# Block of gated convolution, three-branch attention, output projection and gated MLP

A Trainium2 kernel in raw Bass, and a series of changes to it. Each change is traced through the code, then its result is given.

The kernel normalises 1024 rows in two halves and projects them. It mixes a convolution with an attention of compressed, selected and windowed branches, projects the result, and ends with a gated MLP and a final norm. Weights pass through two slots: SP loads `wraw`, the scalar engine makes the high part `whi`, Pool makes the low part `wlo`, and the tensor engine multiplies with both; `w_hi`, `w_lo` and `w_used` count these steps. Attention runs over 16 units of `BEATS` beats, with scores computed a unit ahead of the transposes and value products. In the output and down projections a column tile is copied by the scalar engine (`y_sb`), turned by the tensor engine (`y_tr`) and added into `res` by the vector engine (`y_add`). Semaphore counts order all work between the engines.

## The inputs

The reference program's inputs, by name, type and shape:

~~~text
x: float32 [1, 1024, 1024]
norm1_g: float32 [1, 1024]
w_in: float32 [1, 1024, 2840]
conv_w: float32 [1, 3, 512]
k_cmp_pos: float32 [1, 32, 64]
k_cmp_w1: float32 [1, 2048, 256]
k_cmp_w2: float32 [1, 256, 64]
v_cmp_pos: float32 [1, 32, 64]
v_cmp_w1: float32 [1, 2048, 256]
v_cmp_w2: float32 [1, 256, 64]
gn_conv_g: float32 [1, 512]
gn_nsa_g: float32 [1, 512]
w_out: float32 [1, 1024, 1024]
norm2_g: float32 [1, 1024]
w_gate: float32 [1, 1024, 2816]
w_up: float32 [1, 1024, 2816]
w_down: float32 [1, 2816, 1024]
norm_f_g: float32 [1024]
~~~

## The kernel

This version passes the check below. Parts that the changes do not touch are left out, as marked.

~~~python
from contextlib import ExitStack
import concourse.bass as bass
from concourse import mybir
P = 128
SEQ, DM = 1024, 1024
NT = SEQ // P
KD = DM // P
HALVES, HT = 2, NT // 2
HN = HT * P
CONV = 512
CT = CONV // P
NH, HD, NKV, GQA = 8, 64, 2, 4
CMP_BLOCK, CMP_STRIDE, CMP_HID = 32, 16, 256
NC = (SEQ - CMP_BLOCK) // CMP_STRIDE + 1
NB = NKV * NC
LP = CMP_BLOCK // 2
SEL_BLOCK, SEL_TOP = 64, 16
assert SEQ // SEL_BLOCK <= SEL_TOP
WIN_T = 4
WINDOW = WIN_T * P
DFF = 2816
FT = DFF // P
EPS = 1e-6
NBR = 3
NGATE = NH * NBR
D_IN = 3 * CONV + NH * HD + 6 * NKV * HD + NGATE
Q0 = 3 * CONV
KC0, VC0, KS0, VS0, KW0, VW0 = (Q0 + NH * HD + P * n for n in range(6))
QT = NH * HD // P
FIRST_COLS = [Q0 + P * t for t in range(QT)] + [KS0, KW0, VS0, VW0, KC0, VC0]
N_FIRST = len(FIRST_COLS)
N_IN = N_FIRST + 3 * CT + 1
GATE0 = P - NGATE
ACT_EV = N_FIRST + CT + 1
DVE_EV = N_FIRST + 2 * CT
PIECES = [(0, 8), (8, 8), (16, FT - 16)]
NPC = len(PIECES)
CMP_PC = 4
CMP_PE = {(0, 0): N_FIRST + 3, (0, 1): N_FIRST + 4, (0, 2): N_FIRST + 7, (0, 3): N_FIRST + 8,
          (1, 0): N_IN - 3, (1, 1): N_IN - 2, (1, 2): N_IN - 1, (1, 3): N_IN - 1}
CMP_SP = {N_FIRST: [0], N_FIRST + 1: [1], N_FIRST + 6: [2], N_FIRST + 7: [3], N_FIRST + 10: [4],
          N_FIRST + 11: [5], N_IN - 1: [6, 7]}
W_BACK = HALVES * N_IN
N_OUT = HALVES * KD
N_FFN = 2 * FT + NPC * KD
W_END = W_BACK + N_OUT + HALVES * N_FFN
MASKED = -1.0e38
CMP, SEL, WIN = range(NBR)
FLOOR = -1.0e30
SLOTS = 8
UNITS = NT * NKV
SLOT_COLS = SEQ + WINDOW + P + HD
KiB = 1024
def key_tiles(i):
    j0 = max(0, i - WIN_T)
    sel = [(0, j, P * j) for j in range(i + 1)]
    win = [(1, j, P * (i + 1) + P * (j - j0)) for j in range(j0, i + 1)]
    return sel + win + [(2, 0, P * (i + 1) + P * (i + 1 - j0))]
KTS = [key_tiles(u // NKV) for u in range(UNITS)]
KT_BASE = [sum(len(k) for k in KTS[:u]) for u in range(UNITS + 1)]
ITEMS = 2 * GQA
N_ITEMS = ITEMS * UNITS
BEATS = ITEMS + 1
N_KT = KT_BASE[UNITS]
LAG = 2
GROUP_END = [KT_BASE[u] + max(q for q, (b, _, _) in enumerate(KTS[u]) if b == br)
             for u in range(UNITS) for br in range(NBR)]
GROUP_START = [0] + [e + 1 for e in GROUP_END[:-1]]
def slot_of(n):
    return (n + GQA) % SLOTS
def beat_tiles(u, b):
    n = len(KTS[u])
    return range(KT_BASE[u] + n * b // BEATS, KT_BASE[u] + n * (b + 1) // BEATS)
def unit_of(kt):
    return max(u for u in range(UNITS) if KT_BASE[u] <= kt)
def rows_of(kt):
    u = unit_of(kt)
    return NC if KTS[u][kt - KT_BASE[u]][0] == 2 else P
def groups_ending(kt):
    return [g for g in range(NBR * UNITS) if GROUP_END[g] == kt]
def hymba_block(nc, x, norm1_g, w_in, conv_w, k_cmp_pos, k_cmp_w1, k_cmp_w2, v_cmp_pos, v_cmp_w1,
                v_cmp_w2, gn_conv_g, gn_nsa_g, w_out, norm2_g, w_gate, w_up, w_down, norm_f_g, out):
    f32, f32r = mybir.dt.float32, mybir.dt.float32r
    ALU = mybir.AluOpType
    ACT = mybir.ActivationFunctionType
# ... lines 86 to 99 left out
    with ctx:
# ... lines 101 to 108 left out
        def sem(name):
            return ctx.enter_context(nc.semaphore(name))
        place = [0]
        def small(name, shape, dt=f32):
            size = 4
            for n in shape[1:]:
                size *= n
            t = at(name, place[0], shape, dt)
            place[0] += (size + 31) // 32 * 32
            assert place[0] <= 8 * KiB, place[0]
            return t
        ident = small("ident", [P, P])
        fold = small("fold", [P, HD])
        ones = small("ones", [P, P])
        ssq = small("ssq", [P, NT])
        rms = small("rms", [P, NT])
        inv = small("inv", [P, NT])
        gconv = small("gconv", [P, CT])
        taps = small("taps", [P, 3, CT])
        gates = small("gates", [P, NT, NGATE])
        carry = small("carry", [P, CT, 2])
        pos = small("pos", [P, 2, LP])
        w2d = small("w2d", [P, 2, 2, 2 * HD])
        qscale = small("qscale", [P, QT])
        kcc = small("kcc", [P, 2, NKV, NC + 1], f32r)
        vcc = small("vcc", [P, NKV, 2 * HD], f32r)
        nmax = small("nmax", [P, SLOTS, NBR])
        rsum = small("rsum", [P, SLOTS, NBR])
        rsafe = small("rsafe", [P, SLOTS, NBR])
        rinv = small("rinv", [P, SLOTS, NBR])
# ... lines 139 to 196 left out
        psum = ctx.enter_context(nc.psum_tensor("psum", [P, 8, 512], f32))
# ... lines 198 to 261 left out
        cm_lo = sem("cm_lo")
        y_sb = sem("y_sb")
        y_tr = sem("y_tr")
        y_add = sem("y_add")
        sil = sem("sil")
        glu = sem("glu")
        g_hi = sem("g_hi")
        g_lo = sem("g_lo")
        fin = sem("fin")
        stored = sem("stored")
        block = ctx.enter_context(nc.Block())
        def raw(ap):
            return ap.bitcast(f32)
        def slot(w):
            return w % 2
        def w_of(hf, stage):
            return W_BACK + {"out": KD * hf, "glu": N_OUT + N_FFN * hf, "down": N_OUT + N_FFN * hf + 2 * FT}[stage]
        @block.sync
        def _(sp):
            def load_w(w, par, src, cols=1024):
                sp.wait_ge(w_lo, w - 1)
                sp.dma_start(wraw[:, par, 0:cols].rearrange("p (k m) -> p k m", m=src.shape[2]), src)\
                    .then_inc(w_in_sem[par], 16)
            def cols_of(k):
                if k < N_FIRST:
                    return FIRST_COLS[k]
                if k == N_IN - 1:
                    return D_IN - P
                c, n = divmod(k - N_FIRST, 3)
                return P * c + (CONV, 2 * CONV, 0)[n]
            def store(hf):
                for t in range(HT):
                    sp.wait_ge(fin, HT * hf + t + 1)
                    sp.dma_start(out_t[:, HT * hf + t, :], res[hf][:, t, :]).then_inc(stored, 16)
            for t in range(HT):
                sp.dma_start(xin[0][:, t, :], x_t[:, t, :]).then_inc(x_in[t], 16)
                if t == 0:
                    sp.dma_start(g1b[:, :], norm1_g[0].partition_broadcast(P)).then_inc(g1_in, 16)
            for w in range(2):
                sp.dma_start(wraw[:, w, :].rearrange("p (k m) -> p k m", m=P),
                             w_in_k[:, :, cols_of(w):cols_of(w) + P]).then_inc(w_in_sem[w], 16)
            sp.dma_start(xin[1][:, :, :], x_t[:, HT:NT, :]).then_inc(x_in[HT], 16)
# ... lines 304 to 311 left out
            def stage_out(hf, k):
# ... lines 313 to 320 left out
                elif k in (8, 9):
# ... lines 322 to 324 left out
                    for g in range(NKV):
# ... lines 326 to 328 left out
                        sp.dma_start(kcs[HD:P, n, g, tok - 1 + skip:tok - 1 + HN], src[:, skip:HN])\
                            .then_inc(kc_out[n], 16)
            def stack_k(hf, brs):
                cols = slice(HN * hf, HN * (hf + 1))
                for br in brs:
                    for g in range(NKV):
                        for d in range(2):
                            sp.dma_start(raw(ks[HD * d:HD * (d + 1), br, :, g, cols]),
                                         raw(kT[HD * g:HD * (g + 1), br, :, cols])).then_inc(ks_out[hf], 16)
            def load_w1(j):
                n, pc = divmod(j, CMP_PC)
                if j >= 2:
                    sp.wait_ge(w1_used, j - 1)
                sp.dma_start(w1[:, j % 2, :].rearrange("p (k m) -> p k m", m=CMP_HID),
                             w1_k[n][:, 4 * pc:4 * pc + 4, :]).then_inc(w1_in[j % 2], 16)
            for hf in range(HALVES):
                for k in range(N_IN):
                    w = N_IN * hf + k
                    if w >= 2:
                        load_w(w, slot(w), w_in_k[:, :, cols_of(k):cols_of(k) + P])
                    if k >= 2:
                        stage_out(hf, k - 2)
                    if hf and k in CMP_SP:
                        if k == N_FIRST:
                            sp.wait_ge(x_n, NT)
                            sp.wait_ge(c_ss, CT)
                        for j in CMP_SP[k]:
                            if j < 6:
                                load_w1(j)
            sp.wait_ge(w_used, W_BACK)
            stack_k(0, (0,))
            for j in CMP_SP[N_IN - 1]:
                load_w1(j)
            stack_k(0, (1,))
            stack_k(1, (0, 1))
            def out_tile(m):
                w = W_BACK + m
                c = P * (m % KD)
                load_w(w, slot(w), w_out_k[:, :, c:c + P])
            sp.wait_ge(pt, KT_BASE[UNITS - 1])
            for m in range(2):
                out_tile(m)
            sp.wait_ge(sel_read, UNITS * GQA)
            sp.wait_ge(wc_read, UNITS * GQA)
            sp.dma_start(gnsa[:, :], gn_nsa_g[0].partition_broadcast(P)).then_inc(gn_in, 16)
            sp.dma_start(res[0][:, 0:2, :], x_t[:, 0:2, :]).then_inc(res_in[0], 16)
            for m in range(2, 4):
                out_tile(m)
            sp.wait_ge(o_done, UNITS)
            sp.dma_start(res[0][:, 2:HT, :], x_t[:, 2:HT, :]).then_inc(res_in[0], 16)
            for m in range(4, 4 + HT):
                out_tile(m)
            sp.wait_ge(s_n, NT)
            for t in range(HT):
                out_tile(4 + HT + t)
                sp.dma_start(res[1][:, t, :], x_t[:, HT + t, :]).then_inc(res_in[1], 16)
            sp.wait_ge(cm_lo, HALVES * CT)
            sp.dma_start(g2[:, :], norm2_g[0].partition_broadcast(P)).then_inc(g2_in, 16)
            sp.dma_start(gf[:, :], norm_f_g.partition_broadcast(P)).then_inc(g2_in, 16)
            for m in range(4 + 2 * HT, N_OUT):
                out_tile(m)
# ... lines 390 to 406 left out
        def _(pool):
            def w_lo_of(w, par, cols=1024):
                pool.wait_ge(w_hi, w + 1)
                pool.tensor_tensor(wlo[:, par, 0:cols], wraw[:, par, 0:cols], raw(whi[:, par, 0:cols]),
                                   ALU.subtract).then_inc(w_lo, 1)
# ... lines 412 to 462 left out
            def conv_lo(hf, c):
                pool.wait_ge(cm_hi, CT * hf + c + 1)
                pool.tensor_tensor(mlo[:, hf, c, :], convT[:, c, HN * hf:HN * (hf + 1)], raw(mhi[:, hf, c, :]),
                                   ALU.subtract).then_inc(cm_lo, 1)
            for u in range(UNITS):
# ... lines 468 to 474 left out
                pool.wait_ge(o_part, NBR * (u + 1))
                pool.tensor_tensor(o, parts[:, u % 2, 2, :], parts[:, u % 2, 0, :], ALU.add).then_inc(pool_own, 1)
                pool.wait_ge(pool_own, 8 + u)
                pool.tensor_tensor(o, o, parts[:, u % 2, 1, :], ALU.add).then_inc(o_done, 1)
            for m in range(2, KD):
                w_lo_of(W_BACK + m, slot(W_BACK + m))
# ... lines 481 to 489 left out
                with pool.Fori(0, 2 * FT, 2) as k:
                    for d in range(2):
                        w_lo_of(k + (w0 + d), slot(w0 + d))
                w0 = w_of(hf, "down")
                with pool.Fori(0, KD // 2) as mm:
                    for e in range(2):
                        for n, (_, nk) in enumerate(PIECES):
                            d = NPC * e + n
                            w_lo_of(mm * (2 * NPC) + (w0 + d), slot(w0 + d), nk * P)
        @block.scalar
        def _(act):
            def w_hi_of(w, par, pairs, cols=1024):
                act.wait_ge(w_in_sem[par], pairs * 16)
                act.activation(whi[:, par, 0:cols], wraw[:, par, 0:cols], ACT.Copy).then_inc(w_hi, 1)
            def next_w(w, pairs, cols=1024, par=None):
                act.wait_ge(w_used, w - 1)
                w_hi_of(w, slot(w) if par is None else par, pairs, cols)
            def norm_tile(t):
                act.wait_ge(x_in[t], 16)
                if t:
                    act.wait_ge(x_sq, 2 * t)
                act.activation(junk1[:, :], xin[0][:, t, :], ACT.Square, accum_out=ssq[:, t:t + 1])\
                    .then_inc(x_sq, 1)
                act.wait_ge(x_ms, 2 * t + 1)
                act.activation(rms[:, t:t + 1], ssq[:, t:t + 1], ACT.Sqrt).then_inc(x_sq, 1)
            def norm_hi(n):
                t = n % HT
                for b in range(2):
                    act.wait_ge(tr, 2 * n + b + 1)
                    act.activation(uhi[:, 4 * b:4 * b + 4, P * t:P * (t + 1)],
                                   psum[:, 2 * (n % 2) + b, :].rearrange("p (k m) -> p k m", m=P),
                                   ACT.Copy).then_inc(tr_hi, 1)
            def second_norm(k):
                if k in (1, 2):
                    if k == 1:
                        act.wait_ge(x_in[HT], 16)
                    for t in (2 * k - 2, 2 * k - 1):
                        if t:
                            act.wait_ge(x2_sq, t)
                        act.activation(junk1[:, :], xin[1][:, t, :], ACT.Square,
                                       accum_out=ssq[:, HT + t:HT + t + 1]).then_inc(x2_sq, 1)
                if k == 3:
                    act.wait_ge(x2_ms, 1)
                    act.activation(rms[:, HT:NT], ssq[:, HT:NT], ACT.Sqrt).then_inc(x2_sq, 1)
            def v_hi(hf):
                for br in range(2):
                    act.wait_ge(vt, 3 * hf + br + 1)
                    act.activation(vs[:, br, HT * hf:HT * (hf + 1), :, 0:HD],
                                   psum[:, 6 + br, :].rearrange("p (t g d) -> p t g d", t=HT, g=NKV),
                                   ACT.Copy).then_inc(vt_hi, 1)
            def gate_exp(hf):
                act.wait_ge(vt, 3 * hf + 3)
                act.activation(gates[:, HT * hf:HT * (hf + 1), :],
                               psum[:, 6, :].rearrange("p (t m) -> p t m", m=P)[:, :, GATE0:P],
                               ACT.Exp, scale=-1.0).then_inc(gexp, 1)
            def conv_square(hf, c):
                n = CT * hf + c
# ... lines 547 to 550 left out
            def conv_root(hf):
                act.wait_ge(c_ms, hf + 1)
                act.activation(crms[hf][:, :], crms[hf][:, :], ACT.Sqrt).then_inc(c_rt, 1)
            def evacuate(hf, k):
                w, tok, bank = N_IN * hf + k, HN * hf, 4 + k % 2
                if k < QT:
# ... lines 557 to 560 left out
                    act.activation(qstage[:, k % 2, 0, :], psum[:, bank, :], ACT.Copy,
                                   scale=qscale[:, k:k + 1]).then_inc(act_ev, 1)
                elif k < QT + 2:
                    act.wait_ge(w_used, w + 1)
                    act.activation(kT[:, k - QT, 0, tok:tok + HN], psum[:, bank, :], ACT.Copy).then_inc(act_ev, 1)
                elif k < N_FIRST:
                    act.wait_ge(w_used, w + 1)
                    dst = vraw if k < QT + 4 else kcraw
                    if hf and k >= QT + 4:
                        act.wait_ge(kc_out[k % 2], 64)
                    act.activation(dst[0:HD, k % 2, :], psum[0:HD, bank, :], ACT.Copy).then_inc(act_ev, 1)
                elif k == N_IN - 1:
                    act.wait_ge(w_used, w + 1)
                    act.activation(graw[:, :], psum[:, bank, :], ACT.Copy).then_inc(act_ev, 1)
                elif (k - N_FIRST) % 3 == 0:
                    c = (k - N_FIRST) // 3
                    act.wait_ge(w_used, w + 1)
                    act.wait_ge(dve_ev, DVE_EV * hf + N_FIRST + 2 * c)
                    act.activation(ccs[:, :], psum[:, bank, :], ACT.Copy).then_inc(act_ev, 1)
            def hidden(n):
                act.wait_ge(w1_used, CMP_PC * (n + 1))
                act.activation(hid[0:NB, 0, :], psum[0:NB, n, 0:CMP_HID], ACT.Copy).then_inc(h0, 1)
                act.wait_ge(h1, n + 1)
                act.activation(hid[0:NB, 2, :], hid[0:NB, 1, :], ACT.Tanh, scale=(2 / 3.141592653589793) ** 0.5)\
                    .then_inc(h2, 1)
            def hidden_turned(n):
                act.wait_ge(h4, n + 1)
                act.activation(hidT[:, :, :], psum[:, n, CMP_HID:CMP_HID + 2 * NB].rearrange("p (t m) -> p t m", t=2),
                               ACT.Copy, scale=0.5).then_inc(h5, 1)
            def compressed_hi(n):
                act.wait_ge(m2, n + 1)
                if n == 0:
                    act.activation(kcc[:, 0, :, 0:NC], psum[:, 0, 0:NB].rearrange("p (g m) -> p g m", g=NKV),
                                   ACT.Copy).then_inc(cc_hi, 1)
                else:
                    act.activation(vcc[0:NC, :, 0:HD], psum[0:NC, 1, 0:P].rearrange("p (g d) -> p g d", g=NKV),
                                   ACT.Copy).then_inc(cc_hi, 1)
            act.wait_ge(consts, CONSTS_FIRST)
            act.activation(rms[:, 0:1], ones[:, 0:1], ACT.Sqrt)
            for t in range(HT):
                norm_tile(t)
                if t == 1:
                    act.wait_ge(own, NH)
                if t:
                    norm_hi(t - 1)
                if t == 2:
                    w_hi_of(0, 0, 1)
            norm_hi(HT - 1)
# ... lines 609 to 639 left out
            def exp_item(m):
                n, wc = divmod(m, 2)
                i, s = n // GQA // NKV, slot_of(n)
                n_sel, n_win = P * (i + 1), P * min(i + 1, WIN_T + 1)
                act.wait_ge(wc_read if wc else sel_read, n + 1)
                cols = ((WIN, n_sel, n_win), (CMP, n_sel + n_win, NC)) if wc else ((SEL, 0, n_sel),)
                for br, c0, cn in cols:
# ... lines 647 to 649 left out
            def outputs(g):
                act.wait_ge(pv, GROUP_END[g] + 1)
                act.activation(osb[:, g % 2, :], psum[:, 6 + g % 2, :], ACT.Copy).then_inc(o_sb, 1)
# ... lines 653 to 661 left out
            def square(k, src, col, junk):
                if k:
                    act.wait_ge(s_sq, k)
                act.activation(junk, src, ACT.Square, accum_out=ssq[:, col:col + 1]).then_inc(s_sq, 1)
            def root(ms, c0, c1):
                act.wait_ge(s_ms, ms)
                act.activation(rms[:, c0:c1], ssq[:, c0:c1], ACT.Sqrt).then_inc(s_sq, 1)
            def conv_hi(hf, c):
                act.wait_ge(c_done, CT * hf + c + 1)
                act.activation(mhi[:, hf, c, :], convT[:, c, HN * hf:HN * (hf + 1)], ACT.Copy).then_inc(cm_hi, 1)
# ... lines 672 to 676 left out
            def beside_last(b):
                if b == 0:
                    root(1, 0, NT - 1)
                    act.wait_ge(qk_wc, UNITS * GQA)
                if 1 <= b <= CT:
                    conv_hi(0, b - 1)
                if 3 <= b < 3 + HT:
                    nsa_hi(b - 3)
                if b in (7, 8):
                    w = W_BACK + b - 7
                    next_w(w, w // 2 + 1)
# ... lines 688 to 704 left out
            def copy_y(n, par, bank):
                act.wait_ge(y_tr, n - 1)
                act.activation(yT[:, par, :], psum[:, bank, :], ACT.Copy).then_inc(y_sb, 1)
            def h_square(k, src, t):
                square(sq_base(k) + t, src[:, t, :], HT * (k % 2) + t, nrm[:, 1, :])
            def h_root(k):
                c0 = HT * (k % 2)
                root(ms_base(k) + 1, c0, c0 + HT)
            def h_hi(hf, t):
                for b in range(2):
                    act.wait_ge(tr, tr_h(hf) + 2 * t + b + 1)
                    act.activation(vhi[:, 4 * b:4 * b + 4, P * t:P * (t + 1)],
                                   psum[:, 2 * (t % 2) + b, :].rearrange("p (k m) -> p k m", m=P),
                                   ACT.Copy).then_inc(tr_hi, 1)
# ... lines 719 to 752 left out
            for hf in range(HALVES):
                w0, f0 = w_of(hf, "glu"), FT * hf
                def silu_of(f, par):
                    act.activation(silu[:, par, :], psum[:, 2 * par, :], ACT.Silu).then_inc(sil, 1)
                def glu_step(f, par, first):
                    a = w0 + 1
                    act.wait_ge(w_used, f * 2 + (a - 1))
# ... lines 760 to 765 left out
                    if not first:
                        act.wait_ge(glu, f + f0)
                        act.activation(hhi[:, ds(f - 1, 1), :],
                                       silu[:, 1 - par:2 - par, :], ACT.Copy).then_inc(g_hi, 1)
                glu_step(0, 0, True)
                if hf:
                    act.wait_ge(y_add, N_OUT + KD)
                    for t in range(HT):
                        h_square(2, res[0], t)
# ... lines 775 to 783 left out
                act.wait_ge(glu, f0 + FT)
                act.activation(hhi[:, FT - 1, :], silu[:, 1, :], ACT.Copy).then_inc(g_hi, 1)
                w0, y0 = w_of(hf, "down"), N_OUT + KD * hf
                act.wait_ge(g_lo, f0 + FT)
                last_w = w0 + NPC * KD - 1
                with act.Fori(0, KD // 2 - 1) as mm:
                    for e in range(2):
                        for n in range(NPC):
                            d = NPC * e + n + 1
                            nk = PIECES[(n + 1) % NPC][1]
                            act.wait_ge(w_used, mm * (2 * NPC) + (w0 + d - 1))
                            w_hi_of(mm * (2 * NPC) + (w0 + d), slot(w0 + d), mm * NPC + ((w0 + d) // 2 + 1), nk * P)
                        act.wait_ge(w_used, mm * (2 * NPC) + (w0 + NPC * (e + 1)))
                        copy_y(mm * 2 + (y0 + e), e, 4 + e)
                for e in range(2):
                    for n in range(NPC):
                        w = w0 + NPC * (KD - 2 + e) + n + 1
                        if w < W_END:
                            next_w(w, w // 2 + 1, PIECES[(n + 1) % NPC][1] * P if w <= last_w else 1024)
                        if hf == 0 and e == 0:
                            if n < 2:
                                for t in (2 * n, 2 * n + 1):
                                    h_square(1, res[1], t)
                            else:
                                h_root(1)
                    act.wait_ge(w_used, w0 + NPC * (KD - 2 + e + 1))
                    copy_y(y0 + KD - 2 + e, e, 4 + e)
                    if hf == 0:
                        for t in (2 * e, 2 * e + 1):
                            h_hi(1, t)
            act.wait_ge(y_add, N_OUT + 2 * KD)
            for t in range(HT):
                h_square(3, res[1], t)
            h_root(3)
        @block.tensor
        def _(pe):
            def mm3(bank_ap, w_ap_hi, w_ap_lo, x_hi, x_lo, first, last):
                pe.matmul(bank_ap, w_ap_hi, x_hi, start=first, stop=False)
                pe.matmul(bank_ap, w_ap_hi, x_lo, start=False, stop=False)
                return pe.matmul(bank_ap, w_ap_lo, x_hi, start=False, stop=last)
            def dense(par, bank, xh, xl, k0=0, nk=KD, first=True, last=True):
                for k in range(nk):
                    c = slice(P * k, P * (k + 1))
                    ins = mm3(psum[:, bank, :], whi[:, par, c], wlo[:, par, c], xh[:, k0 + k, :], xl[:, k0 + k, :],
                              first and k == 0, last and k == nk - 1)
                return ins
# ... lines 830 to 838 left out
            def first_tile(hf, k):
                w = N_IN * hf + k
                pe.wait_ge(w_lo, w + 1)
                dense(slot(w), 4 + k, uhi, ulo).then_inc(w_used, 1)
# ... lines 843 to 868 left out
            def conv_sum(hf, c):
                pe.wait_ge(c_sq, CT * hf + c + 1)
                pe.matmul(psum[:, 2, :], ones[:, :], csq[hf][:, c % 2, :], start=c == 0, stop=c == CT - 1)\
                    .then_inc(c_ss, 1)
# ... lines 873 to 960 left out
            def scores(m):
                n, wc = divmod(m, 2)
                u, j = divmod(n, GQA)
                i, g = divmod(u, NKV)
                q = qs[:, i // HT, GQA * g + j, P * (i % HT):P * (i % HT + 1)]
                n_sel, n_win = P * (i + 1), P * min(i + 1, WIN_T + 1)
                def against(br, bank, start_key, keys):
                    for c in range(0, keys, 512):
                        cn = min(512, keys - c)
                        o = psum[:, bank + c // 512, 0:cn]
                        for part in range(2):
                            ins = pe.matmul(o, q, ks[:, br, part, g, start_key + c:start_key + c + cn],
                                            start=part == 0, stop=part == 1)
                    return ins
                if n:
                    pe.wait_ge(wc_read if wc else sel_read, n)
                if u == HT * NKV and j == 0:
                    pe.wait_ge(ks_out[1], 16 * 8)
                if wc:
                    against(1, 2, n_sel - n_win, n_win)
                    for part in range(2):
                        ins = pe.matmul(psum[:, 3, P:P + NC + 1], q, kcc[:, part, g, :],
                                        start=part == 0, stop=part == 1)
                    ins.then_inc(qk_wc, 1)
                else:
                    against(0, 0, 0, n_sel).then_inc(qk_sel, 1)
            def transposes(kt):
                u = unit_of(kt)
                col, rows = KTS[u][kt - KT_BASE[u]][2], rows_of(kt)
                if kt == KT_BASE[u]:
                    pe.wait_ge(exped, ITEMS * (u + 1))
                if kt >= 2:
                    pe.wait_ge(pt_lo, kt - 1)
                for j in range(GQA):
                    s = slot_of(GQA * u + j)
                    ins = pe.transpose(psum[0:rows, 4 + kt % 2, P * j:P * (j + 1)], probs[:, s, col:col + rows],
                                       ident[:, :])
                ins.then_inc(pt, 1)
            def values(kt):
                u = unit_of(kt)
                br, t, _ = KTS[u][kt - KT_BASE[u]]
                g, rows, group = u % NKV, rows_of(kt), NBR * u + br
                v = vcc[0:rows, g, :] if br == 2 else vs[:, br, t, g, :]
                pe.wait_ge(pt_lo, kt + 1)
                first, last = kt == GROUP_START[group], kt == GROUP_END[group]
                if first and group >= 2:
                    pe.wait_ge(o_part, group - 1)
                o = psum[:, 6 + group % 2, :]
                pe.matmul(o, v, pthi[kt % 3][0:rows, :], start=first, stop=False)
                pe.matmul(o, v, ptlo[kt % 3][0:rows, :], start=False, stop=last).then_inc(pv, 1)
                for e in groups_ending(kt - 1):
                    folded(e)
# ... lines 1013 to 1031 left out
            def nsa_turn(t):
                pe.wait_ge(s_n, t + 1)
                pe.wait_ge(tr_lo, TR_NSA + t - 1)
                for k in range(CT):
                    ins = pe.transpose(psum[:, t % 2, P * k:P * (k + 1)],
                                       nnsa[t // HT][:, t % 2, P * k:P * (k + 1)], ident[:, :])
                ins.then_inc(tr, 1)
            for u in range(UNITS):
                for b in range(BEATS):
                    m = ITEMS * (u + 1) + b + 1
                    if b < ITEMS and m < N_ITEMS:
                        scores(m)
                    for kt in beat_tiles(u, b):
                        transposes(kt)
                        if kt >= LAG:
                            values(kt - LAG)
                    if u == UNITS - 1 and 2 <= b < 2 + HT:
                        nsa_turn(b - 2)
            for kt in range(N_KT - LAG, N_KT):
                values(kt)
            def turn(n, par):
                pe.wait_ge(y_sb, n + 1)
                for t in range(HT):
                    ins = pe.transpose(psum[:, 6 + par, P * t:P * (t + 1)], yT[:, par, P * t:P * (t + 1)],
                                       ident[:, :])
                ins.then_inc(y_tr, 1)
            def project(n, par, hf):
                pe.wait_ge(w_lo, n + (W_BACK + 1))
                dense(slot(W_BACK + par), 4 + par, mhi[:, hf], mlo[:, hf]).then_inc(w_used, 1)
            def h_turn(hf, t):
                pe.wait_ge(s_n, NT + HT * hf + t + 1)
                for b in range(2):
                    n = tr_h(hf) + 2 * t + b
                    pe.wait_ge(tr_lo, n - 3 if t >= 2 else tr_h(hf))
                    for k in range(4):
                        ins = pe.transpose(psum[:, 2 * (t % 2) + b, P * k:P * (k + 1)],
                                           nrm[:, t % 2, P * (4 * b + k):P * (4 * b + k + 1)], ident[:, :])
                    ins.then_inc(tr, 1)
# ... lines 1070 to 1078 left out
            for n in range(2, KD):
# ... lines 1080 to 1086 left out
                else:
                    pe.wait_ge(y_add, n - 3)
                turn(n - 2, n % 2)
                if n < 2 + HT:
# ... lines 1091 to 1094 left out
            def out_step(n, par):
                pe.wait_ge(y_sb, n - 1)
                project(n, par, 1)
                pe.wait_ge(y_add, n - 3)
                turn(n - 2, par)
            with pe.Fori(KD, N_OUT - 2, 2) as n:
# ... lines 1101 to 1106 left out
            for e in range(2):
                pe.wait_ge(y_add, N_OUT - 3 + e)
                turn(N_OUT - 2 + e, e)
            for hf in range(HALVES):
# ... lines 1111 to 1115 left out
                        pe.wait_ge(w_lo, w0 + 2 * f + d + 1)
                        dense(slot(w0 + d), 2 * f + d, vhi, vlo).then_inc(w_used, 1)
                with pe.Fori(2, FT, 2) as f:
                    for e in range(2):
                        pe.wait_ge(glu, f + (f0 + e - 1))
                        for d in range(2):
                            pe.wait_ge(w_lo, f * 2 + (w0 + 2 * e + d + 1))
                            dense(slot(w0 + d), 2 * e + d, vhi, vlo).then_inc(w_used, 1)
                w0, y0 = w_of(hf, "down"), N_OUT + KD * hf
                def down(m, e, first=False):
                    pe.wait_ge(y_sb, m + (y0 + e - 1))
                    for n, (k0, nk) in enumerate(PIECES):
                        d = NPC * e + n
                        if first:
                            pe.wait_ge(g_lo, f0 + k0 + nk)
                            pe.wait_ge(g_hi, f0 + k0 + nk)
                        pe.wait_ge(w_lo, m * NPC + (w0 + d + 1))
                        dense(slot(w0 + d), 4 + e, hhi, hlo, k0, nk, n == 0, n == NPC - 1).then_inc(w_used, 1)
                def down_step(m, e):
                    down(m, e)
                    pe.wait_ge(y_add, m + (y0 + e - 3))
                    turn(m + (y0 + e - 2), e)
                for e in range(2):
                    down(0, e, e == 0)
                with pe.Fori(2, KD if hf else KD - 2, 2) as m:
                    for e in range(2):
                        down_step(m, e)
                if hf == 0:
                    for e in range(2):
                        down_step(KD - 2, e)
                        for t in (2 * e, 2 * e + 1):
                            h_turn(1, t)
                for e in range(2):
                    pe.wait_ge(y_add, y0 + KD - 3 + e)
                    turn(y0 + KD - 2 + e, e)
        @block.vector
        def _(dve):
            class Own:
                n = 0
            def did(ins):
                ins.then_inc(own, 1)
                Own.n += 1
            def settle():
                dve.wait_ge(own, Own.n)
            for h in range(NH):
                did(dve.memset(qscale[HD * (h % 2):HD * (h % 2 + 1), h // 2:h // 2 + 1],
                               HD ** -0.5 * 2.0 ** (h + 1)))
            def norm_tile(t):
                dve.wait_ge(x_sq, 2 * t + 1)
                dve.tensor_scalar(ssq[:, t:t + 1], ssq[:, t:t + 1], 1.0 / DM, EPS, ALU.mult, ALU.add)\
                    .then_inc(x_ms, 1)
                dve.wait_ge(x_sq, 2 * t + 2)
                dve.reciprocal(inv[:, t:t + 1], rms[:, t:t + 1]).then_inc(x_ms, 1)
                dve.wait_ge(x_ms, 2 * t + 2)
                if t == 0:
                    dve.wait_ge(g1_in, 16)
                norm_x(t)
            def norm_x(n):
                o = xin[n // HT][:, n % HT, :]
                dve.scalar_tensor_tensor(o, o, inv[:, n:n + 1], g1b[:, :], ALU.mult, ALU.mult).then_inc(x_n, 1)
            def norm_lo(n):
                t = n % HT
# ... lines 1178 to 1182 left out
            def second_norm(k):
# ... lines 1184 to 1187 left out
                if k == 4:
                    dve.wait_ge(x2_sq, HT + 1)
                    dve.reciprocal(inv[:, HT:NT], rms[:, HT:NT]).then_inc(x2_ms, 1)
                    dve.wait_ge(x2_ms, 2)
                if 4 <= k < 4 + HT:
# ... lines 1193 to 1358 left out
            def weigh(u):
                i, g = divmod(u, NKV)
                s = slice(slot_of(GQA * u), slot_of(GQA * u) + GQA)
                dve.wait_ge(exped, ITEMS * (u + 1))
                did(dve.tensor_scalar(rsafe[:, s, :], rsum[:, s, :], 1e-30, None, ALU.max))
                settle()
# ... lines 1365 to 1370 left out
            def weighed(gr):
# ... lines 1372 to 1377 left out
                dve.tensor_tensor(parts[:, u % 2, br, :].rearrange("p (h d) -> p h d", d=HD),
                                  psum[:, 6 + gr % 2, 0:GQA * HD].rearrange("p (h d) -> p h d", d=HD), w,
                                  ALU.mult).then_inc(o_part, 1)
            def lo_tile(kt):
                rows = rows_of(kt)
# ... lines 1383 to 1385 left out
                for gr in groups_ending(kt - LAG - 1):
                    weighed(gr)
            def mean(c0, c1, width, squares):
                dve.wait_ge(s_sq, squares)
                dve.tensor_scalar(ssq[:, c0:c1], ssq[:, c0:c1], 1.0 / width, EPS, ALU.mult, ALU.add)\
                    .then_inc(s_ms, 1)
            def inverse(steps, c0, c1, roots):
                dve.wait_ge(s_sq, roots)
                dve.reciprocal(inv[:, c0:c1], rms[:, c0:c1]).then_inc(s_ms, 1)
                dve.wait_ge(s_ms, steps)
            def nsa_norm(t):
                if t % HT >= 2:
                    dve.wait_ge(tr, TR_NSA + t - 1)
                dve.scalar_tensor_tensor(nnsa[t // HT][:, t % 2, :], nsa[:, t, :], inv[:, t:t + 1], gnsa[:, :],
                                         ALU.mult, ALU.mult).then_inc(s_n, 1)
            def nsa_lo(t):
                dve.wait_ge(tr_hi, TR_NSA + t + 1)
                c = P * (t % HT)
                dve.tensor_tensor(mlo[:, t // HT, CT:KD, c:c + P],
                                  psum[:, t % 2, :].rearrange("p (k m) -> p k m", m=P),
                                  raw(mhi[:, t // HT, CT:KD, c:c + P]), ALU.subtract).then_inc(tr_lo, 1)
            def beside_last(b):
                if b == 0:
                    inverse(2, 0, NT - 1, NT)
                    dve.wait_ge(gn_in, 16)
                    dve.wait_ge(qk_wc, UNITS * GQA)
                if 1 <= b < 1 + HT:
                    nsa_norm(b - 1)
                if 3 <= b < 3 + HT:
                    nsa_lo(b - 3)
            dve.wait_ge(consts, CONSTS_ALL)
            for m in range(ITEMS):
# ... lines 1418 to 1430 left out
            for kt in range(N_KT - LAG - 1, N_KT):
                for gr in groups_ending(kt):
                    weighed(gr)
            def h_mean(k):
                c0 = HT * (k % 2)
                mean(c0, c0 + HT, DM, sq_base(k) + HT)
            def h_inverse(k):
                c0 = HT * (k % 2)
                inverse(ms_base(k) + 2, c0, c0 + HT, sq_base(k) + HT + 1)
            def h_norm(hf, t):
                if t >= 2:
                    dve.wait_ge(tr, tr_h(hf) + 2 * (t - 1))
                c = HT * hf + t
                dve.scalar_tensor_tensor(nrm[:, t % 2, :], res[hf][:, t, :], inv[:, c:c + 1], g2[:, :],
                                         ALU.mult, ALU.mult).then_inc(s_n, 1)
            def h_lo(hf, t):
                for b in range(2):
                    dve.wait_ge(tr_hi, tr_h(hf) + 2 * t + b + 1)
                    sl = (slice(None), slice(4 * b, 4 * b + 4), slice(P * t, P * (t + 1)))
                    dve.tensor_tensor(vlo[sl], psum[:, 2 * (t % 2) + b, :].rearrange("p (k m) -> p k m", m=P),
                                      raw(vhi[sl]), ALU.subtract).then_inc(tr_lo, 1)
            def add_y(n, par, dst):
                dve.wait_ge(y_tr, n + 1)
                dve.tensor_tensor(dst, dst, psum[:, 6 + par, :].rearrange("p (t m) -> p t m", t=HT), ALU.add)\
                    .then_inc(y_add, 1)
            def add_col(n):
                c = P * (n % KD)
                hf = n // KD % HALVES
                add_y(n, n % 2, res[hf][:, :, c:c + P])
            def final(hf, t):
                c = HT * hf + t
                dve.scalar_tensor_tensor(res[hf][:, t, :], res[hf][:, t, :], inv[:, c:c + 1], gf[:, :],
                                         ALU.mult, ALU.mult).then_inc(fin, 1)
# ... lines 1464 to 1498 left out
            for hf in range(HALVES):
                f0, w0 = FT * hf, w_of(hf, "glu")
                def glu_of(f, par):
                    dve.wait_ge(sil, f + (f0 + 1))
                    dve.wait_ge(w_used, f * 2 + (w0 + 2))
                    dve.tensor_tensor(silu[:, par, :], silu[:, par, :], psum[:, 2 * par + 1, :], ALU.mult)\
                        .then_inc(glu, 1)
                    dve.wait_ge(g_hi, f + (f0 + 1))
                    dve.tensor_tensor(hlo[:, ds(f, 1), :], silu[:, par:par + 1, :], raw(hhi[:, ds(f, 1), :]),
                                      ALU.subtract).then_inc(g_lo, 1)
                if hf:
                    h_mean(2)
                    glu_of(0, 0)
                    h_inverse(2)
                    for t in range(HT):
                        final(0, t)
                    glu_of(1, 1)
                with dve.Fori(hf, FT // 2) as ff:
                    for e in range(2):
                        glu_of(ff * 2 + e, e)
                y0 = N_OUT + KD * hf
                with dve.Fori(0, KD // 2 if hf else KD // 2 - 2) as mm:
                    for d in range(2):
                        add_y(mm * 2 + (y0 + d), d, res[hf][:, :, ds(mm * (2 * P) + P * d, P)])
                if hf == 0:
                    h_mean(1)
                    h_inverse(1)
                    for t in range(2):
                        h_norm(1, t)
                    for e in range(2):
                        add_col(y0 + KD - 4 + e)
                        for t in (2 * e, 2 * e + 1):
                            h_lo(1, t)
                        if e == 0:
                            for t in range(2, HT):
                                h_norm(1, t)
                    for n in range(y0 + KD - 2, y0 + KD):
                        add_col(n)
            h_mean(3)
            h_inverse(3)
            for t in range(HT):
                final(1, t)
CONSTS_FIRST = 2 + 1 + 2
CONSTS_ALL = CONSTS_FIRST + 3
VECS = 16 * (1 + 3 + 2 * 3)
TR_NSA = 2 * NT
def sq_base(k):
    return NT + 2 + (HT + 1) * k
def ms_base(k):
    return 4 + 2 * k
def tr_h(hf):
    return TR_NSA + NT + 2 * HT * hf
_INS = ["x", "norm1_g", "w_in", "conv_w", "k_cmp_pos", "k_cmp_w1", "k_cmp_w2", "v_cmp_pos", "v_cmp_w1",
        "v_cmp_w2", "gn_conv_g", "gn_nsa_g", "w_out", "norm2_g", "w_gate", "w_up", "w_down", "norm_f_g"]
def kernel(**inputs):
# ... lines 1554 to 1558 left out
    for name in _INS:
        a = np.ascontiguousarray(inputs[name])
        arrays[f"in_{name}"] = a
        args.append(nc.dram_tensor(f"in_{name}", a.shape, mybir.dt.from_np(a.dtype), kind="ExternalInput").ap())
    args.append(nc.dram_tensor("out_h", (1, SEQ, DM), mybir.dt.float32, kind="ExternalOutput").ap())
# ... lines 1564 to 1567 left out
~~~

## The check

Each version is built for the chip and then run in the instruction-level simulator with its race detector on. The run must end, and the outputs must be finite and agree with the reference within bounds. A version can fail by a data race (a PSUM bank conflict among them), a semaphore race, a deadlock, NaN or inf, wrong values, a read of memory that it has not written, or a refusal by the build. The simulator fills memory that was never written with NaN and refuses most reads of bytes that still belong to an earlier tile.

## Change 1, to the kernel above

~~~diff
--- before.py
+++ after.py
@@ -126,6 +126,7 @@
         gconv = small("gconv", [P, CT])
         taps = small("taps", [P, 3, CT])
         gates = small("gates", [P, NT, NGATE])
+        spare = small("spare", [P, 1])
         carry = small("carry", [P, CT, 2])
         pos = small("pos", [P, 2, LP])
         w2d = small("w2d", [P, 2, 2, 2 * HD])
@@ -268,6 +269,8 @@
         g_hi = sem("g_hi")
         g_lo = sem("g_lo")
         fin = sem("fin")
+        scaled = sem("scaled")
+        fin_last = sem("fin_last")
         stored = sem("stored")
         block = ctx.enter_context(nc.Block())
         def raw(ap):
@@ -291,7 +294,10 @@
                 return P * c + (CONV, 2 * CONV, 0)[n]
             def store(hf):
                 for t in range(HT):
-                    sp.wait_ge(fin, HT * hf + t + 1)
+                    if HT * hf + t == NT - 1:
+                        sp.wait_ge(fin_last, 1)
+                    else:
+                        sp.wait_ge(fin, HT * hf + t + 1)
                     sp.dma_start(out_t[:, HT * hf + t, :], res[hf][:, t, :]).then_inc(stored, 16)
             for t in range(HT):
                 sp.dma_start(xin[0][:, t, :], x_t[:, t, :]).then_inc(x_in[t], 16)
@@ -353,13 +359,9 @@
                             sp.wait_ge(x_n, NT)
                             sp.wait_ge(c_ss, CT)
                         for j in CMP_SP[k]:
-                            if j < 6:
-                                load_w1(j)
+                            load_w1(j)
             sp.wait_ge(w_used, W_BACK)
-            stack_k(0, (0,))
-            for j in CMP_SP[N_IN - 1]:
-                load_w1(j)
-            stack_k(0, (1,))
+            stack_k(0, (0, 1))
             stack_k(1, (0, 1))
             def out_tile(m):
                 w = W_BACK + m
@@ -813,8 +815,13 @@
                             h_hi(1, t)
             act.wait_ge(y_add, N_OUT + 2 * KD)
             for t in range(HT):
-                h_square(3, res[1], t)
-            h_root(3)
+                act.wait_ge(s_sq, sq_base(3) + HT + t)
+                act.activation(nrm[:, 1, 0:P], res[1][:, t, DM - P:DM], ACT.Square,
+                               accum_out=rms[:, HT + t:HT + t + 1]).then_inc(s_sq, 1)
+            root(ms_base(3) + 1, HT, NT)
+            act.wait_ge(s_ms, ms_base(3) + 2)
+            act.activation(res[1][:, HT - 1, :], res[1][:, HT - 1, :], ACT.Copy, scale=inv[:, NT - 1:NT])\
+                .then_inc(scaled, 1)
         @block.tensor
         def _(pe):
             def mm3(bank_ap, w_ap_hi, w_ap_lo, x_hi, x_lo, first, last):
@@ -1122,10 +1129,14 @@
                             pe.wait_ge(w_lo, f * 2 + (w0 + 2 * e + d + 1))
                             dense(slot(w0 + d), 2 * e + d, vhi, vlo).then_inc(w_used, 1)
                 w0, y0 = w_of(hf, "down"), N_OUT + KD * hf
-                def down(m, e, first=False):
+                def down(m, e, first=False, last=False):
                     pe.wait_ge(y_sb, m + (y0 + e - 1))
                     for n, (k0, nk) in enumerate(PIECES):
                         d = NPC * e + n
+                        if last and n == 1:
+                            for y in range(y0 + KD - 3, y0 + KD - 1):
+                                pe.wait_ge(y_add, y - 1)
+                                turn(y, y % 2)
                         if first:
                             pe.wait_ge(g_lo, f0 + k0 + nk)
                             pe.wait_ge(g_hi, f0 + k0 + nk)
@@ -1137,17 +1148,17 @@
                     turn(m + (y0 + e - 2), e)
                 for e in range(2):
                     down(0, e, e == 0)
-                with pe.Fori(2, KD if hf else KD - 2, 2) as m:
+                with pe.Fori(2, KD - 2, 2) as m:
                     for e in range(2):
                         down_step(m, e)
-                if hf == 0:
-                    for e in range(2):
-                        down_step(KD - 2, e)
-                        for t in (2 * e, 2 * e + 1):
-                            h_turn(1, t)
-                for e in range(2):
-                    pe.wait_ge(y_add, y0 + KD - 3 + e)
-                    turn(y0 + KD - 2 + e, e)
+                down_step(KD - 2, 0)
+                for t in range(2) if hf == 0 else ():
+                    h_turn(1, t)
+                down(KD - 2, 1, last=True)
+                for t in range(2, HT) if hf == 0 else ():
+                    h_turn(1, t)
+                pe.wait_ge(y_add, y0 + KD - 2)
+                turn(y0 + KD - 1, 1)
         @block.vector
         def _(dve):
             class Own:
@@ -1405,7 +1416,7 @@
                                   psum[:, t % 2, :].rearrange("p (k m) -> p k m", m=P),
                                   raw(mhi[:, t // HT, CT:KD, c:c + P]), ALU.subtract).then_inc(tr_lo, 1)
             def beside_last(b):
-                if b == 0:
+                if b == 1:
                     inverse(2, 0, NT - 1, NT)
                     dve.wait_ge(gn_in, 16)
                     dve.wait_ge(qk_wc, UNITS * GQA)
@@ -1517,7 +1528,7 @@
                     for e in range(2):
                         glu_of(ff * 2 + e, e)
                 y0 = N_OUT + KD * hf
-                with dve.Fori(0, KD // 2 if hf else KD // 2 - 2) as mm:
+                with dve.Fori(0, KD // 2 - 2) as mm:
                     for d in range(2):
                         add_y(mm * 2 + (y0 + d), d, res[hf][:, :, ds(mm * (2 * P) + P * d, P)])
                 if hf == 0:
@@ -1525,18 +1536,24 @@
                     h_inverse(1)
                     for t in range(2):
                         h_norm(1, t)
-                    for e in range(2):
-                        add_col(y0 + KD - 4 + e)
-                        for t in (2 * e, 2 * e + 1):
-                            h_lo(1, t)
-                        if e == 0:
-                            for t in range(2, HT):
-                                h_norm(1, t)
-                    for n in range(y0 + KD - 2, y0 + KD):
+                    add_col(y0 + KD - 4)
+                    for t in range(2):
+                        h_lo(1, t)
+                        h_norm(1, t + 2)
+                    for n in range(y0 + KD - 3, y0 + KD - 1):
                         add_col(n)
-            h_mean(3)
-            h_inverse(3)
-            for t in range(HT):
+                    for t in range(2, HT):
+                        h_lo(1, t)
+                    add_col(y0 + KD - 1)
+                else:
+                    for n in range(y0 + KD - 4, y0 + KD):
+                        add_col(n)
+            dve.wait_ge(s_sq, sq_base(3) + 2 * HT)
+            did(dve.tensor_tensor(ssq[:, HT:NT], ssq[:, HT:NT], rms[:, HT:NT], ALU.add))
+            settle()
+            mean(HT, NT, DM, sq_base(3) + 2 * HT)
+            inverse(ms_base(3) + 2, HT, NT, sq_base(3) + 2 * HT + 1)
+            for t in range(HT - 1):
                 final(1, t)
 CONSTS_FIRST = 2 + 1 + 2
 CONSTS_ALL = CONSTS_FIRST + 3
~~~

The change squares the closing norm's last columns into `rms`, adds `rms` to `ssq`, scales the last tile on the scalar engine, stores it behind `fin_last`, and reorders the closing turns, adds and loads. Two things are to be checked: whether `s_sq` reaches `sq_base(3) + HT` before the scalar engine's last-column squares wait on it, and whether an instruction raises `fin_last` for `store`.

`sq_base(3)` is NT + 2 + (HT + 1) * 3 = 25: ten increments for the attention norm, then four squares and a root for each of norms 0, 1 and 2. In the kernel above, the four `h_square(3, res[1], t)` calls wait for 25 to 28 and bring `s_sq` to 29. The diff removes them, and its first last-column square waits for `sq_base(3) + HT + t`, which is 29 at t = 0. The increments still to come are that square's own, those of the three squares after it and that of `root` behind them.

The scalar engine therefore holds 25 against 29 and waits for increments queued at or behind itself. The vector engine waits for `s_sq` 33 before it sums `ssq` and `rms`, so no `final(1, t)` is issued; `fin` stays at 4 and `store(1)` stops at `fin` 5.

`fin_last` is a second fault: the diff declares it and waits on it, but adds no increment. Its wait belongs to tile 7, behind the unmet `fin` 5, so the circle on `s_sq` is met first.

Verdict: it deadlocks.

Result: the version deadlocked.

~~~text
DeadlockException: Deadlock detected!
simulate(): machine quiescent with 17 timeline(s) still parked — deadlock:
  Core 0: ACT waits for an instruction of its own.
  The program has branches, so an instruction said to be still to come may never run.
  Core 0: ACT is stuck at I-2631 (Activation, kernel.py:819): s_sq (Sem170) is 25 and must be >= 29. ACT I-2631 (Activation, kernel.py:819) would add 1, but ACT is stuck at it; 4 more instructions would add to it.
  Core 0: DVE i
~~~

## Change 2, to the kernel above

This one passes the check and is taken as given; a later change starts from it.

~~~diff
--- before.py
+++ after.py
@@ -1122,10 +1122,14 @@
                             pe.wait_ge(w_lo, f * 2 + (w0 + 2 * e + d + 1))
                             dense(slot(w0 + d), 2 * e + d, vhi, vlo).then_inc(w_used, 1)
                 w0, y0 = w_of(hf, "down"), N_OUT + KD * hf
-                def down(m, e, first=False):
+                def down(m, e, first=False, last=False):
                     pe.wait_ge(y_sb, m + (y0 + e - 1))
                     for n, (k0, nk) in enumerate(PIECES):
                         d = NPC * e + n
+                        if last and n == 1:
+                            for y in range(y0 + KD - 3, y0 + KD - 1):
+                                pe.wait_ge(y_add, y - 1)
+                                turn(y, y % 2)
                         if first:
                             pe.wait_ge(g_lo, f0 + k0 + nk)
                             pe.wait_ge(g_hi, f0 + k0 + nk)
~~~

## Change 3, on top of change 2

~~~diff
--- before.py
+++ after.py
@@ -126,6 +126,7 @@
         gconv = small("gconv", [P, CT])
         taps = small("taps", [P, 3, CT])
         gates = small("gates", [P, NT, NGATE])
+        spare = small("spare", [P, 1])
         carry = small("carry", [P, CT, 2])
         pos = small("pos", [P, 2, LP])
         w2d = small("w2d", [P, 2, 2, 2 * HD])
@@ -268,6 +269,8 @@
         g_hi = sem("g_hi")
         g_lo = sem("g_lo")
         fin = sem("fin")
+        scaled = sem("scaled")
+        fin_last = sem("fin_last")
         stored = sem("stored")
         block = ctx.enter_context(nc.Block())
         def raw(ap):
@@ -291,7 +294,10 @@
                 return P * c + (CONV, 2 * CONV, 0)[n]
             def store(hf):
                 for t in range(HT):
-                    sp.wait_ge(fin, HT * hf + t + 1)
+                    if HT * hf + t == NT - 1:
+                        sp.wait_ge(fin_last, 1)
+                    else:
+                        sp.wait_ge(fin, HT * hf + t + 1)
                     sp.dma_start(out_t[:, HT * hf + t, :], res[hf][:, t, :]).then_inc(stored, 16)
             for t in range(HT):
                 sp.dma_start(xin[0][:, t, :], x_t[:, t, :]).then_inc(x_in[t], 16)
@@ -353,13 +359,9 @@
                             sp.wait_ge(x_n, NT)
                             sp.wait_ge(c_ss, CT)
                         for j in CMP_SP[k]:
-                            if j < 6:
-                                load_w1(j)
+                            load_w1(j)
             sp.wait_ge(w_used, W_BACK)
-            stack_k(0, (0,))
-            for j in CMP_SP[N_IN - 1]:
-                load_w1(j)
-            stack_k(0, (1,))
+            stack_k(0, (0, 1))
             stack_k(1, (0, 1))
             def out_tile(m):
                 w = W_BACK + m
@@ -496,6 +498,8 @@
                         for n, (_, nk) in enumerate(PIECES):
                             d = NPC * e + n
                             w_lo_of(mm * (2 * NPC) + (w0 + d), slot(w0 + d), nk * P)
+            pool.wait_ge(scaled, 1)
+            pool.tensor_tensor(res[1][:, HT - 1, :], res[1][:, HT - 1, :], gf[:, :], ALU.mult).then_inc(fin_last, 1)
         @block.scalar
         def _(act):
             def w_hi_of(w, par, pairs, cols=1024):
@@ -596,7 +600,7 @@
                     act.activation(vcc[0:NC, :, 0:HD], psum[0:NC, 1, 0:P].rearrange("p (g d) -> p g d", g=NKV),
                                    ACT.Copy).then_inc(cc_hi, 1)
             act.wait_ge(consts, CONSTS_FIRST)
-            act.activation(rms[:, 0:1], ones[:, 0:1], ACT.Sqrt)
+            act.activation(spare[:, :], ones[:, 0:1], ACT.Sqrt)
             for t in range(HT):
                 norm_tile(t)
                 if t == 1:
@@ -800,6 +804,13 @@
                         w = w0 + NPC * (KD - 2 + e) + n + 1
                         if w < W_END:
                             next_w(w, w // 2 + 1, PIECES[(n + 1) % NPC][1] * P if w <= last_w else 1024)
+                        if hf and e == 1:
+                            if n == 0:
+                                act.activation(spare[:, :], ones[:, 0:1], ACT.Sqrt)
+                            if n == 1:
+                                act.wait_ge(y_add, y0 + KD - 1)
+                                for t in range(HT):
+                                    square(sq_base(3) + t, res[1][:, t, 0:DM - P], HT + t, nrm[:, 1, 0:DM - P])
                         if hf == 0 and e == 0:
                             if n < 2:
                                 for t in (2 * n, 2 * n + 1):
@@ -813,8 +824,13 @@
                             h_hi(1, t)
             act.wait_ge(y_add, N_OUT + 2 * KD)
             for t in range(HT):
-                h_square(3, res[1], t)
-            h_root(3)
+                act.wait_ge(s_sq, sq_base(3) + HT + t)
+                act.activation(nrm[:, 1, 0:P], res[1][:, t, DM - P:DM], ACT.Square,
+                               accum_out=rms[:, HT + t:HT + t + 1]).then_inc(s_sq, 1)
+            root(ms_base(3) + 1, HT, NT)
+            act.wait_ge(s_ms, ms_base(3) + 2)
+            act.activation(res[1][:, HT - 1, :], res[1][:, HT - 1, :], ACT.Copy, scale=inv[:, NT - 1:NT])\
+                .then_inc(scaled, 1)
         @block.tensor
         def _(pe):
             def mm3(bank_ap, w_ap_hi, w_ap_lo, x_hi, x_lo, first, last):
@@ -1521,7 +1537,7 @@
                     for e in range(2):
                         glu_of(ff * 2 + e, e)
                 y0 = N_OUT + KD * hf
-                with dve.Fori(0, KD // 2 if hf else KD // 2 - 2) as mm:
+                with dve.Fori(0, KD // 2 - 2) as mm:
                     for d in range(2):
                         add_y(mm * 2 + (y0 + d), d, res[hf][:, :, ds(mm * (2 * P) + P * d, P)])
                 if hf == 0:
@@ -1529,18 +1545,24 @@
                     h_inverse(1)
                     for t in range(2):
                         h_norm(1, t)
-                    for e in range(2):
-                        add_col(y0 + KD - 4 + e)
-                        for t in (2 * e, 2 * e + 1):
-                            h_lo(1, t)
-                        if e == 0:
-                            for t in range(2, HT):
-                                h_norm(1, t)
-                    for n in range(y0 + KD - 2, y0 + KD):
+                    add_col(y0 + KD - 4)
+                    for t in range(2):
+                        h_lo(1, t)
+                        h_norm(1, t + 2)
+                    for n in range(y0 + KD - 3, y0 + KD - 1):
                         add_col(n)
-            h_mean(3)
-            h_inverse(3)
-            for t in range(HT):
+                    for t in range(2, HT):
+                        h_lo(1, t)
+                    add_col(y0 + KD - 1)
+                else:
+                    for n in range(y0 + KD - 4, y0 + KD):
+                        add_col(n)
+            dve.wait_ge(s_sq, sq_base(3) + 2 * HT)
+            did(dve.tensor_tensor(ssq[:, HT:NT], ssq[:, HT:NT], rms[:, HT:NT], ALU.add))
+            settle()
+            mean(HT, NT, DM, sq_base(3) + 2 * HT)
+            inverse(ms_base(3) + 2, HT, NT, sq_base(3) + 2 * HT + 1)
+            for t in range(HT - 1):
                 final(1, t)
 CONSTS_FIRST = 2 + 1 + 2
 CONSTS_ALL = CONSTS_FIRST + 3
~~~

The change squares most of the second half's columns before the last add, finishes the last tile on the scalar and pool engines behind `fin_last`, and reorders the vector engine's closing adds. Two things are to be checked: whether the tensor engine's unchanged `turn` and `h_turn` order lets every `y_add` wait be met, and whether `ssq` and `rms` are summed before `root` overwrites `rms`.

In half 0 the vector loop adds columns y0 to y0 + 3, so `y_add` reaches y0 + 4, enough for the turns of y0 + 4 and y0 + 5. After `add_col(y0 + 4)` come `h_lo` of tiles 0 and 1 and `h_norm` of tiles 2 and 3, which is what `h_turn(1, 2)` and `h_turn(1, 3)` await. The turns of y0 + 6 and y0 + 7 need `y_add` y0 + 5 and y0 + 6, and both adds precede `h_lo(1, 2)`. In half 1 the scalar engine waits for `y_add` y0 + 7 after its `next_w` of weight 197, the last, so the tensor engine can finish `down` and turn y0 + 6. Every wait is met.

The partial squares take `s_sq` from 25 to 29, and the last-column squares into `rms` take it to 33. The vector engine waits for 33, adds `rms` into `ssq`, settles, and `mean` raises `s_ms` to 11. `root` waits for exactly `ms_base(3) + 1` = 11, so it overwrites `rms` after the sum. `s_ms` 12 then releases the scaling, `scaled` releases Pool, and Pool raises `fin_last` to 1.

Verdict: it passes the check.

Result: the version passed the check.

## Change 4, on top of change 3

~~~diff
--- before.py
+++ after.py
@@ -60,7 +60,7 @@
 KT_BASE = [sum(len(k) for k in KTS[:u]) for u in range(UNITS + 1)]
 ITEMS = 2 * GQA
 N_ITEMS = ITEMS * UNITS
-BEATS = ITEMS + 1
+BEATS = ITEMS + 0
 N_KT = KT_BASE[UNITS]
 LAG = 2
 GROUP_END = [KT_BASE[u] + max(q for q, (b, _, _) in enumerate(KTS[u]) if b == br)
@@ -1055,12 +1055,12 @@
             for u in range(UNITS):
                 for b in range(BEATS):
                     m = ITEMS * (u + 1) + b + 1
-                    if b < ITEMS and m < N_ITEMS:
-                        scores(m)
                     for kt in beat_tiles(u, b):
                         transposes(kt)
                         if kt >= LAG:
                             values(kt - LAG)
+                    if b < ITEMS and m < N_ITEMS:
+                        scores(m)
                     if u == UNITS - 1 and 2 <= b < 2 + HT:
                         nsa_turn(b - 2)
             for kt in range(N_KT - LAG, N_KT):
@@ -1157,17 +1157,17 @@
                     turn(m + (y0 + e - 2), e)
                 for e in range(2):
                     down(0, e, e == 0)
-                with pe.Fori(2, KD if hf else KD - 2, 2) as m:
+                with pe.Fori(2, KD - 2, 2) as m:
                     for e in range(2):
                         down_step(m, e)
-                if hf == 0:
-                    for e in range(2):
-                        down_step(KD - 2, e)
-                        for t in (2 * e, 2 * e + 1):
-                            h_turn(1, t)
-                for e in range(2):
-                    pe.wait_ge(y_add, y0 + KD - 3 + e)
-                    turn(y0 + KD - 2 + e, e)
+                down_step(KD - 2, 0)
+                for t in range(2) if hf == 0 else ():
+                    h_turn(1, t)
+                down(KD - 2, 1, last=True)
+                for t in range(2, HT) if hf == 0 else ():
+                    h_turn(1, t)
+                pe.wait_ge(y_add, y0 + KD - 2)
+                turn(y0 + KD - 1, 1)
         @block.vector
         def _(dve):
             class Own:
@@ -1425,7 +1425,7 @@
                                   psum[:, t % 2, :].rearrange("p (k m) -> p k m", m=P),
                                   raw(mhi[:, t // HT, CT:KD, c:c + P]), ALU.subtract).then_inc(tr_lo, 1)
             def beside_last(b):
-                if b == 0:
+                if b == 1:
                     inverse(2, 0, NT - 1, NT)
                     dve.wait_ge(gn_in, 16)
                     dve.wait_ge(qk_wc, UNITS * GQA)
~~~

The change sets `BEATS` to `ITEMS`, issues `scores` after each beat's tiles, moves the vector engine's `inverse` to beat 1, and turns two columns inside the last `down`. Two things are to be checked: whether the turns inside `down` find their `y_sb` and `y_add` counts reachable, and whether every step of the scalar engine's `beside_last`, both `next_w` calls included, is reached within `BEATS`.

Before piece 1, `down(KD - 2, 1, last=True)` turns y0 + 5 and y0 + 6, needing `y_sb` y0 + 7 and `y_add` y0 + 5. Column y0 + 6 is copied after `w_used` w0 + 21 and `y_tr` y0 + 5, both raised by `down_step(KD - 2, 0)`. Column y0 + 4, turned in that step, brings `y_add` to y0 + 5. These counts are reachable.

With `BEATS` at 8, b runs from 0 to 7. `conv_hi` uses beats 1 to 4 and `nsa_hi` 3 to 6, but `if b in (7, 8):` splits weight 46 at beat 7 and weight 47 at beat 8. Beat 8 no longer exists, so `w_hi` leaves the beats at 47.

Pool's split of weight 47 waits for `w_hi` 48, and its sixteenth `o_done` is queued behind it. `project` with n = 1 waits for `w_lo` 48, as does SP's load of weight 49. Even if all the scalar engine's remaining splits, weights 48 to 197, were run, `w_hi` would end at 197 against the 198 Pool finally asks: the increment is never made up.

Verdict: it deadlocks.

Result: the version deadlocked.

~~~text
DeadlockException: Deadlock detected!
simulate(): machine quiescent with 52 timeline(s) still parked — deadlock:
  core 0 I-2073: parked on SemWait { wait: SyncWait { sync_type: semaphore, id: 165, ant_name: Some("o_done"), wait_mode: sem_ge_imm, wait_value: Some(16), wait_reg: None }, receive_overhead_ns: 4 }
  core 0 I-356: parked on SemWait { wait: SyncWait { sync_type: semaphore, id: 103, ant_name: Some("w_lo"), wait_mode: sem_ge_imm, wait_value: Some(48), wait_reg: None }, receive_overhead_ns: 0 }
  core 0 I-5832: parked on DeviceAcquire { device: Engine { engine: PE, component: WAIT_STAGE }, role: OTHER, parts: DeviceParts { mask: 65535, mode: 0 } }
[cut]
~~~
